# A change to a kernel

A Trainium2 kernel in raw Bass. Each change is traced through the code before it is run; then its result is given, and at the end why.

## The inputs

From the reference program:

~~~python
D_MODEL = 1024
BATCH = 1
SEQ = 1024
DEPTH = 2
CTX_LEN = 256
GRID_W = 64
N_MIXERS = 2
NA_HEADS = 16
NA_HEAD_DIM = D_MODEL // NA_HEADS
NA_WIN_ROWS = 8
NA_WIN_COLS = 16
DIFF_HEADS = 8
DIFF_HEAD_DIM = D_MODEL // (2 * DIFF_HEADS)
ROPE_THETA = 10000.0
Q_BLOCK = 128
N_EXPERTS = 16
N_GROUPS = 4
EXPERTS_PER_GROUP = N_EXPERTS // N_GROUPS
TOP_K = 2
D_EXPERT = 1024
N_MOD = 6
NORM_EPS = 1e-6
N_NA_LAYERS = (DEPTH + 1) // 2
N_DIFF_LAYERS = DEPTH // 2
kernel_name = "hybrid_natten_diffattn_grouped_moe_dit"
_drawn_inputs = setup_inputs
def setup_inputs(seed: int = 0) -> dict:
    key = jax.random.key(seed)
    ks = jax.random.split(key, 19)
    d = D_MODEL
    inv = d ** -0.5
    def normal(k, shape, std):
        return jax.random.normal(k, shape, jnp.float32) * std
    return {
        "x": normal(ks[0], (BATCH, SEQ, d), 1.0),
        "c": normal(ks[1], (BATCH, d), 1.0),
        "ctx": normal(ks[2], (BATCH, CTX_LEN, d), 1.0),
        "c_ctx": normal(ks[3], (d,), 1.0),
        "mod_w": normal(ks[4], (DEPTH, d, N_MOD * d), 0.5 * inv),
        "mod_b": normal(ks[5], (DEPTH, N_MOD * d), 0.02),
        "norm_mix": 1.0 + normal(ks[6], (DEPTH, d), 0.02),
        "norm_ffn": 1.0 + normal(ks[7], (DEPTH, d), 0.02),
        "w_qkv": normal(ks[8], (DEPTH, d, 3 * d), inv),
        "w_o": normal(ks[9], (DEPTH, d, d), inv),
        "na_rpb": normal(ks[10], (N_NA_LAYERS, NA_HEADS, 2 * NA_WIN_ROWS - 1, 2 * NA_WIN_COLS - 1), 0.1),
        "diff_lambda": normal(ks[11], (N_DIFF_LAYERS, 4, DIFF_HEAD_DIM), 0.1),
        "diff_subln": 1.0 + normal(ks[12], (N_DIFF_LAYERS, 2 * DIFF_HEAD_DIM), 0.02),
        "router_w": normal(ks[13], (d, N_EXPERTS), inv),
        "router_b": normal(ks[14], (N_EXPERTS,), 0.01),
        "expert_w_gate": normal(ks[15], (DEPTH, N_EXPERTS, d, D_EXPERT), inv),
        "expert_w_up": normal(ks[16], (DEPTH, N_EXPERTS, d, D_EXPERT), inv),
        "expert_w_down": normal(ks[17], (DEPTH, N_EXPERTS, D_EXPERT, d), D_EXPERT ** -0.5),
        "final_norm": 1.0 + normal(ks[18], (d,), 0.02),
    }
def setup_inputs(seed=0):
    import zlib
    import numpy as np
    out = dict(_drawn_inputs(seed))
    spreads = {}
    factors = {'norm_mix': 3.398, 'na_rpb': 4.908, 'diff_subln': 8.0, 'final_norm': 2.908}
    for name, (base, spread) in spreads.items():
        noise = np.random.default_rng([zlib.crc32(name.encode()), seed]).standard_normal(out[name].shape)
        drawn = base * np.exp(spread * noise) if base else spread * noise
        out[name] = jnp.asarray(drawn.astype(out[name].dtype))
    for name, factor in factors.items():
        out[name] = (out[name] * factor).astype(out[name].dtype)
    return out
~~~

## The kernel

This version passes the check below. Parts that the changes do not touch are left out, as marked.

~~~python
import math
from contextlib import ExitStack
import concourse.bass as bass
import numpy as np
from concourse import mybir
F32 = mybir.dt.float32
I32 = mybir.dt.int32
ACT = mybir.ActivationFunctionType
ALU = mybir.AluOpType
AX = mybir.AxisListType
P = 128
D = 1024
KD = D // P
SEQ, CTX = 1024, 256
LT, CT = SEQ // P, CTX // P
NT = LT + CT
NTOK = SEQ + CTX
GRID_W = 64
HALF = 512
NMOD = 6
NE, NG, EPG = 16, 4, 4
EPS = 1e-6
NEG = -1.0e30
HD = 64
SCALE = HD ** -0.5
GROUPS = D // P
WIN_ROWS, WIN_COLS = 8, 16
# ... lines 28 to 42 left out
def shape_constants():
# ... lines 44 to 55 left out
    rows = (j[None] >= rp[:, None]) & (j[None] < rp[:, None] + WIN_ROWS)
# ... lines 57 to 69 left out
    return c, np.ascontiguousarray(trig, np.float32), np.ascontiguousarray(tok, np.int32)
class Steps:
    def __init__(self, eng, sem, base=0):
        self.eng, self.sem, self.base, self.n = eng, sem, base, 0
    def then(self, ins):
        ins.then_inc(self.sem, 1)
        self.n += 1
        self.eng.wait_ge(self.sem, self.base + self.n)
def window(t):
    if t >= LT:
        return 0, 0
    return (t - 2, 5) if 2 <= t < 6 else (0, 4) if t < 2 else (4, 4)
def build(nc, a):
    out = a["out"]
    dram = lambda name, shape, dt=F32: nc.dram_tensor(name, shape, dt, kind="Internal").ap()
    mods = dram("mods", [2, 2, NMOD * D])
    toep = dram("toep", [16, GRID_W, 15, GRID_W])
    h_dram = dram("h_rows", [NTOK, D])
    idx_dram = [dram(f"slot_token{l}", [(ITEMS[l] + 1) * CAP[l], 16], I32) for l in range(2)]
    ys = dram("slot_out", [max(ITEMS[l] * CAP[l] for l in range(2)), D])
    top = ExitStack()
    seen = {}
    def unique(name):
        seen[name] = seen.get(name, 0) + 1
        return name if seen[name] == 1 else f"{name}_{seen[name]}"
    def sb(c, name, shape, dt=F32):
        return c.enter_context(nc.sbuf_tensor(unique(name), shape, dt))
    stage_sems = []
    software = {"idx_cleared", "slots_cleared", "rt_scattered", "idx_in", "x_gathered", "y_in0", "y_in1", "y_in2"}
    def sem(c, name):
        handle = nc.alloc_semaphore(name=unique(name))
        if name not in software:
            stage_sems.append(handle)
        return handle
    with top:
        x = sb(top, "x_res", [P, NT, D])
        con = sb(top, "con", [P, C_ALL])
        rows = sb(top, "rows", [P, 4, D])
# ... lines 108 to 114 left out
        ps = top.enter_context(nc.psum_tensor("ps", [P, 8 * HALF], F32))
        bank = lambda n, c0=0, c1=HALF: ps[:, n * HALF + c0:n * HALF + c1]
        ident = con[:, C_ID:C_ID + P]
        def modulation():
            with ExitStack() as c:
# ... lines 120 to 126 left out
                s_c, s_x, s_b, s_con, s_toep = (sem(c, n) for n in ("c_in", "x_in", "bias_in", "con_in", "toep_out"))
                w_in = [sem(c, f"modw_in{n}") for n in range(4)]
                s_act, s_mm, s_add, s_rows, s_out = (sem(c, n) for n in ("silu_done", "mod_mm", "mod_add", "mod_rows", "mod_out"))
                s_zero, s_idx = sem(c, "zero_set"), sem(c, "idx_cleared")
                block = c.enter_context(nc.Block())
                @block.sync
                def _(sp):
                    sp.dma_start(cc[:, 0, :], a["c"].rearrange("b (p k) -> p (b k)", k=KD)).then_inc(s_c, 16)
                    sp.dma_start(cc[:, 1, :], a["c_ctx"].rearrange("(p k) -> p k", k=KD)).then_inc(s_c, 16)
                    for l in range(2):
                        src = a["mod_w"][l].rearrange("(p k) n -> p k n", k=KD)
                        with sp.Fori(0, NP // 4) as it:
                            for s in range(4):
                                sp.wait_ge(s_mm, it * 4 + l * NP + s + 1)
                                sp.dma_start(W[:, s], src[:, :, bass.ds((it * 4 + s) * HALF, HALF)]).then_inc(w_in[s], 16)
                    for l in range(2):
                        sp.wait_ge(s_rows, 2 * l + 2)
                        sp.dma_start(mods[l], modr[:, l, :]).then_inc(s_out, 16)
                    sp.wait_ge(s_out, 32)
                @block.scalar
                def _(act):
                    act.dma_start(con[:, :], a["consts"]).then_inc(s_con, 16)
                    for l in range(2):
                        act.dma_start(modr[:, l, :], a["mod_b"][l].partition_broadcast(2)).then_inc(s_b, 16)
                        act.dma_start(gn[:, l, 0, :], a["norm_mix"][l].partition_broadcast(2)).then_inc(s_b, 16)
                        act.dma_start(gn[:, l, 1, :], a["norm_ffn"][l].partition_broadcast(2)).then_inc(s_b, 16)
                    act.wait_ge(s_c, 32)
                    nc.scalar.activation(cact[:, :, :], cc[:, :, :], ACT.Silu).then_inc(s_act, 1)
                    act.dma_start(x[:, 0:LT, :], a["x"][0].rearrange("(t p) d -> p t d", p=P)).then_inc(s_x, 16)
                    act.dma_start(x[:, LT:NT, :], a["ctx"][0].rearrange("(t p) d -> p t d", p=P)).then_inc(s_x, 16)
                    for h in range(16):
                        src = a["rpb_pad"][h]
                        src = bass.AP(src.tensor, src.offset + GRID_W - 1, [[P, 15], [-1, GRID_W], [1, GRID_W]])
                        act.dma_start(toep[h].rearrange("q r k -> r q k"), src).then_inc(s_toep, 16)
                    act.wait_ge(s_x, 32)
                    act.wait_ge(s_con, 16)
                    act.wait_ge(s_toep, 256)
                @block.tensor
                def _(pe):
                    pe.wait_ge(s_act, 1)
                    pe.sem_inc(s_mm, 4)
                    for l in range(2):
                        with pe.Fori(0, NP // 4) as it:
                            for s in range(4):
                                pe.wait_ge(w_in[s], (it + l * (NP // 4) + 1) * 16)
                                pe.wait_ge(s_add, it * 4 + l * NP + s + 1)
                                for k in range(KD):
                                    m = nc.tensor.matmul(bank(s)[0:2, :], cact[:, :, k], W[:, s, k, :],
                                                         start=k == 0, stop=k == KD - 1)
                                m.then_inc(s_mm, 1)
                @block.vector
                def _(dve):
# ... lines 179 to 195 left out
                def _(pool):
                    nc.gpsimd.memset(zero[:, :], 0).then_inc(s_zero, 1)
                    pool.wait_ge(s_zero, 1)
                    for l in range(2):
                        flat = idx_dram[l].rearrange("s n -> (s n)")
                        total = (ITEMS[l] + 1) * CAP[l] * 16
                        per = total // P
                        pool.dma_start(flat.rearrange("(p n) -> p n", p=P), zero[:, 0:per]).then_inc(s_idx, 16)
                    pool.wait_ge(s_idx, 32)
        def normed(l, mode, T, source, hT=None, rw=None, attn=None):
            with ExitStack() as c:
# ... lines 207 to 211 left out
                s_rows, s_ss, s_rstd, s_sc, s_h, s_g, s_x = (sem(c, n) for n in (
# ... lines 213 to 223 left out
                elif source == "project":
                    oT, wo, wo_in = attn
                    tmp = sb(c, "gated", [P, 4, HALF])
                    s_y = sem(c, "y_ready")
                block = c.enter_context(nc.Block())
# ... lines 229 to 231 left out
                adds = {"combine": 1, "project": 2, None: 0}[source]
# ... lines 233 to 235 left out
                at = lambda u, lag: 0 <= u - lag < T
                L_SQ, L_RS, L_SC, L_H, L_TR, L_EV, L_RT = 1, 1, 2, 2, 3, 3, 4
                @block.sync
                def _(sp):
# ... lines 240 to 250 left out
                    if mode != "mix":
                        for t in range(T):
                            sp.wait_ge(s_h, t + 1)
                            dst = out[0, t * P:(t + 1) * P, :] if mode == "final" else h_dram[t * P:(t + 1) * P, :]
# ... lines 255 to 258 left out
                def _(pe):
# ... lines 260 to 263 left out
                    def project(t):
# ... lines 265 to 297 left out
                def _(act):
                    for u in step_range:
                        if source == "combine" and at(u, 0):
                            act.wait_ge(s_in[u % 3], 32 * (u // 3 + 1))
                            nc.scalar.activation(y[:, u % 3, 0, :], y[:, u % 3, 0, :], ACT.Copy, scale=gates[:, u, 0:1]).then_inc(s_m, 1)
                        if at(u, L_SQ):
# ... lines 304 to 306 left out
                            if adds:
                                act.wait_ge(s_x, adds * (t + 1))
                            nc.scalar.activation(junk[:, :], x[:, t, :], ACT.Square, accum_out=ss[:, t:t + 1]).then_inc(s_ss, 1)
                        if mode != "final" and at(u, L_EV):
# ... lines 311 to 314 left out
                            nc.scalar.activation(hT[:, 0:4, col(t)], bank(tbank(t)).rearrange("p (k n) -> p k n", n=P),
                                                 ACT.Copy).then_inc(s_eva, 1)
                @block.vector
                def _(dve):
                    dve.wait_ge(s_rows, NROWS)
                    if source == "combine":
                        dve.wait_ge(s_gr, 16 * streams)
                    if source == "project":
                        dve.wait_ge(wo_in, 16 * (4 + streams))
                    for u in step_range:
                        if source == "combine" and at(u, 0):
                            y0, y1 = y[:, u % 3, 0, :], y[:, u % 3, 1, :]
                            dve.wait_ge(s_m, u + 1)
# ... lines 328 to 333 stand in the diff
                                dve.wait_ge(s_y, n + 1)
                                if n >= 4:
                                    dve.wait_ge(s_x, n - 3)
                                nc.vector.tensor_tensor(tmp[:, n % 4, :], bank(n % 3), rows[:, 2 if u >= LT else 3, h * HALF:(h + 1) * HALF],
                                                        ALU.mult).then_inc(s_g, 1)
                        if at(u, L_SC):
# ... lines 340 to 349 left out
                        if mode != "final" and at(u, L_EV):
# ... lines 351 to 354 left out
                            nc.vector.tensor_copy(hT[:, 4:8, col(t)], bank(tbank(t) + 1).rearrange("p (k n) -> p k n", n=P)).then_inc(s_evd, 1)
                @block.gpsimd
                def _(pool):
                    pool.wait_ge(s_rows, NROWS)
                    def gather(t):
                        if t >= 3:
                            pool.wait_ge(s_x, t - 2)
# ... lines 362 to 364 left out
                    if source == "combine":
                        gather(0)
                        gather(1)
# ... lines 368 to 379 stand in the diff
                            nc.gpsimd.tensor_scalar(std[:, t:t + 1], ss[:, t:t + 1], 1.0 / D, EPS, ALU.mult, ALU.add).then_inc(s_rstd, 1)
                            pool.wait_ge(s_rstd, 2 * t + 1)
                            nc.gpsimd.tensor_tensor(rstd[:, t:t + 1], std[:, t:t + 1], con[:, C_HALF:C_HALF + 1], ALU.pow).then_inc(s_rstd, 1)
                        if mode != "final" and at(u, L_H):
                            t = u - L_H
                            pool.wait_ge(s_sc, t + 1)
                            nc.gpsimd.tensor_tensor(hr[:, t % 3, :], hr[:, t % 3, :], ab[:, 2 * (t >= LT) + 1, :], ALU.add).then_inc(s_h, 1)
        def load_output_weights(sp, l, hT, wo_in):
            wo = a["w_o"][l].rearrange("(k p) n -> p k n", p=P)
            for k in range(0, KD, 2):
                sp.dma_start(hT[:, k:k + 2, 0:D], wo[:, k:k + 2, :]).then_inc(wo_in, 16)
            for v in range(2 if l == 0 else 1):
                sp.dma_start(rows[:, 3 - v, :], mods[l, v, 2 * D:3 * D].partition_broadcast(P)).then_inc(wo_in, 16)
# ... lines 393 to 403 stand in the diff
                rl = sb(c, "na_suminv", [P, 2])
# ... lines 405 to 412 stand in the diff
                                        "na_out_taken", "na_outT_psum", "na_outT", "na_bias_in", "na_bias_table"))
                block = c.enter_context(nc.Block())
                steps = [(t, h) for t in range(NT) for h in range(2)]
# ... lines 416 to 418 left out
                NM, NQK = len(chunks), 6
                chunk_bank = (0, 1, 2, 3, 0, 1, 4, 5, 7)
                def keys(s):
                    k0, n = window(steps[s][0])
                    return list(range(k0, k0 + n)) + list(range(LT, NT))
                def parts(s):
                    k0, n = window(steps[s][0])
# ... lines 426 to 432 left out
                S = lambda s, c0, c1: ps[:, (s % 2) * 2 * HALF + c0:(s % 2) * 2 * HALF + c1]
# ... lines 434 to 436 left out
                def _(sp):
                    src = a["w_qkv"][0].rearrange("(k p) n -> p k n", p=P)
                    tv = toep.rearrange("h q r k -> (h q) (r k)")
                    with sp.Fori(0, GROUPS) as g:
                        sp.wait_ge(s_mm, g * NM + 1)
                        for j in range(3):
                            sp.dma_start(wq[:, j], src[:, :, bass.ds(g * P + j * D, P)]).then_inc(w_in, 16)
                        sp.wait_ge(s_tab, g * 4 + 1)
                        for h in range(2):
                            for r in range(2):
                                sp.dma_start(raw[r * GRID_W:(r + 1) * GRID_W, h, :],
                                             tv[bass.ds((g * 2 + h) * GRID_W, GRID_W), (1 - r) * GRID_W:(1 - r + TABR) * GRID_W]).then_inc(s_raw, 16)
                    sp.wait_ge(s_mm, GROUPS * NM + 1)
                    load_output_weights(sp, 0, hT, wo_in)
                @block.gpsimd
                def _(pool):
                    pool.sem_inc(s_tab, 1)
                    nc.gpsimd.memset(zeros, 0.0).then_inc(s_z, 1)
                    pool.wait_ge(s_z, 1)
                    rest = ys.rearrange("(p n) (b d) -> p (n b) d", p=P, d=HALF)
                    for n in range(0, rest.shape[1], 16):
                        m = min(16, rest.shape[1] - n)
                        pool.dma_start(rest[:, n:n + m, :], zeros.unsqueeze(1).to_broadcast([P, m, HALF])).then_inc(s_cleared, 16)
                    pool.wait_ge(s_cleared, 16 * -(-rest.shape[1] // 16))
                    with pool.Fori(0, GROUPS) as g:
                        pool.wait_ge(s_raw, (g + 1) * 64)
                        pool.wait_ge(s_pre, g * NS + 1)
                        for h in range(2):
                            v = lambda z, j0, j1: z[:, h, j0 * GRID_W:j1 * GRID_W].rearrange("p (j k) -> p j k", k=GRID_W)
                            nc.gpsimd.tensor_tensor(v(ted, 0, TABR), v(raw, 0, TABR),
                                                    con[:, C_EDGE:C_INT].unsqueeze(1).to_broadcast([P, TABR, GRID_W]), ALU.add).then_inc(s_tab, 1)
                            nc.gpsimd.tensor_tensor(tin[:, h, :], raw[:, h, 2 * GRID_W:(2 + INTR) * GRID_W],
                                                    con[:, C_INT:C_P4], ALU.add).then_inc(s_tab, 1)
                @block.tensor
                def _(pe):
                    pe.sem_inc(s_mm, 1)
                    def project(g, n):
                        kind, c0, w = chunks[n]
# ... lines 475 to 477 left out
                        if 4 <= n < NQK:
                            pe.wait_ge(s_qk, g * NQK + n - 3)
                        if kind == "v":
                            for t in range(w):
                                for k in range(KD):
                                    m = nc.tensor.matmul(bank(b, t * P, (t + 1) * P), hT[:, k, (c0 + t) * P:(c0 + t + 1) * P],
                                                         wq[:, 2, k, :], start=k == 0, stop=k == KD - 1)
                        else:
                            for k in range(KD):
                                m = nc.tensor.matmul(bank(b, 0, w), wq[:, 0 if kind == "q" else 1, k, :],
                                                     hT[:, k, c0:c0 + w], start=k == 0, stop=k == KD - 1)
                        m.then_inc(s_mm, 1)
                    for n in range(NQK):
                        project(0, n)
# ... lines 492 to 508 stand in the diff
                        scores(1)
                        pe.wait_ge(s_v, g * 3 + 3)
                        if not first:
                            pe.wait_ge(s_oT, g * NT)
                        for s in range(NS):
# ... lines 514 to 535 left out
                            if s == NS - 2 and not last:
                                pe.wait_ge(s_pre, (g + 1) * NS + 1)
                                project(g + 1, 0)
                                project(g + 1, 1)
                        if not last:
                            for n in range(2, NQK):
                                project(g + 1, n)
                        pe.wait_ge(s_oT, g * NT + NT - 1)
                        out_transpose(NT - 1)
                    group(0, False, first=True)
                    with pe.Fori(1, GROUPS - 1) as g:
                        group(g, False)
                    group(GROUPS - 1, True)
# ... lines 549 to 554 stand in the diff
                            dve.wait_ge(s_mm, g * NM + NQK + n + 2)
                            nc.vector.tensor_copy(V[:, t0:t0 + w, :], bank(chunk_bank[NQK + n], 0, w * P).rearrange("p (t n) -> p t n", n=P)).then_inc(s_v, 1)
                        take_values(0)
                        dve.wait_ge(s_tab, (g + 1) * 4 + 1)
                        def soft(s):
                            t, h = steps[s]
                            k0, n = window(t)
                            dve.wait_ge(s_S, g * NS + s + 1)
# ... lines 563 to 565 left out
                            if n:
                                j0 = 2 * k0 - 2 * t + 6
                                bias = tin[:, h, :] if n == 5 else ted[:, h, j0 * GRID_W:(j0 + WIN_ROWS) * GRID_W]
                                nc.vector.tensor_tensor(pb[:, s % 3, 0:w], S(s, 0, w), bias, ALU.add).then_inc(s_rl, 1)
                            else:
                                dve.sem_inc(s_rl, 1)
                            nc.vector.tensor_copy(pb[:, s % 3, w:w + CTX], S(s, w, w + CTX)).then_inc(s_pre, 1)
# ... lines 573 to 577 left out
                        def take(s):
# ... lines 579 to 584 left out
                            nc.vector.tensor_scalar(osb[:, t % 2, h * HD:(h + 1) * HD], O(s), rl[:, s % 2:s % 2 + 1], None, ALU.mult).then_inc(s_osb, 1)
# ... lines 586 to 592 left out
                            take(s)
                @block.scalar
                def _(act):
# ... lines 596 to 603 stand in the diff
                        def exp(s):
                            w = len(keys(s)) * P
                            act.wait_ge(s_max, g * NS + s + 1)
                            nc.scalar.activation(pb[:, s % 3, 0:w], pb[:, s % 3, 0:w], ACT.Exp, bias=mx[:, s % 4:s % 4 + 1],
                                                 accum_out=ls[:, s % 4:s % 4 + 1]).then_inc(s_exp, 1)
                        def outT(t):
                            act.wait_ge(s_oTp, g * NT + t + 1)
                            nc.scalar.activation(oT[:, bass.ds(g * NTOK + t * P, P)], OT, ACT.Copy).then_inc(s_oT, 1)
                        exp(0)
                        for s in range(NS):
                            t, h = steps[s]
                            for r, (i0, i1) in enumerate(rounds(s)):
# ... lines 616 to 618 left out
                                nc.scalar.activation(pT[:, s % 2, i0 * P:i1 * P], bank(5 + r, 0, (i1 - i0) * P), ACT.Copy).then_inc(s_pT, 1)
# ... lines 620 to 633 left out
        def differential(hT, oT, wo_in):
            with ExitStack() as c:
                wq = sb(c, "df_wqkv", [P, 3, KD, P])
                qT = sb(c, "df_qT", [P, SEQ])
                kT = sb(c, "df_kT", [P, NTOK])
# ... lines 639 to 642 left out
                pT = rows[:, :, :].rearrange("p r d -> p (r d)")[:, 0:2 * NTOK].rearrange("p (b n) -> p b n", b=2)
# ... lines 644 to 655 left out
                w_in, s_mm, s_qk, s_v, s_S, s_max, s_exp, s_T, s_pT, s_o, s_cf, s_dif, s_on, s_osb, s_oTp, s_oT, s_rop, s_sin, s_cos, s_rot, s_lin, s_lam, s_half = (
# ... lines 657 to 660 left out
                block = c.enter_context(nc.Block())
                chunks = [("q", 0, 512), ("q", 512, 512), ("k", 0, 512), ("k", 512, 512), ("k", 1024, 256),
                          ("v", 0, 4), ("v", 4, 4), ("v", 8, 2)]
                NM, NQK, NROT = len(chunks), 5, 4
                parts = (((0, 0, 512), (512, 512, 512), (SEQ, SEQ, CTX)),
                         ((NTOK, SEQ, CTX), (NTOK + CTX, 0, 512), (NTOK + CTX + 512, 512, 512)))
                S = lambda m: ps[:, m * NTOK:(m + 1) * NTOK]
# ... lines 668 to 674 left out
                def _(sp):
                    sp.dma_start(trig[:, :, :], a["trig"].rearrange("p (a n) -> p a n", a=2)).then_inc(s_lin, 16)
                    sp.dma_start(lam[:, :, :], a["diff_lambda"][0].rearrange("a d -> (a d)").partition_broadcast(P)
                                 .rearrange("p (a d) -> p a d", a=4)).then_inc(s_lin, 16)
                    sp.dma_start(gsub[:, :], a["diff_subln"][0].rearrange("(p a) -> p a", a=1)).then_inc(s_lin, 16)
                    src = a["w_qkv"][1].rearrange("(k p) n -> p k n", p=P)
                    with sp.Fori(0, GROUPS) as g:
                        sp.wait_ge(s_mm, g * NM + 1)
                        for j in range(3):
                            sp.dma_start(wq[:, j], src[:, :, bass.ds(g * P + j * D, P)]).then_inc(w_in, 16)
                    sp.wait_ge(s_mm, GROUPS * NM + 1)
                    load_output_weights(sp, 1, hT, wo_in)
                @block.gpsimd
                def _(pool):
                    pool.wait_ge(s_lin, 48)
                    with pool.Fori(0, GROUPS) as g:
                        for r in range(NROT):
                            i, cols = rot(r)
                            pool.wait_ge(s_rop, g * NROT + r + 1)
                            nc.gpsimd.tensor_tensor(rq[:, i, cols], rq[:, i, cols], trig[:, 0, cols], ALU.mult).then_inc(s_cos, 1)
                        for t in range(LT):
                            pool.wait_ge(s_on, g * 4 * LT + 4 * t + 3)
                            nc.gpsimd.tensor_tensor(oss[:, 2:3], oss[:, 1:2], con[:, C_HALF:C_HALF + 1], ALU.pow).then_inc(s_on, 1)
                @block.tensor
                def _(pe):
                    pe.sem_inc(s_mm, 1)
                    def project(g, n):
                        kind, c0, w = chunks[n]
# ... lines 703 to 716 left out
                    def group(g, last, first=False):
                        for r in range(NROT):
                            i, cols = rot(r)
                            pe.wait_ge(s_qk, g * NQK + r + 1)
                            nc.tensor.matmul(bank(r), con[:, C_PERM:C_PERM + P], rq[:, i, cols],
                                             start=True, stop=True).then_inc(s_rop, 1)
                        def scores(t, m, which):
                            r = slice(m * HD, (m + 1) * HD)
                            for n in which:
                                c0, k0, w = parts[m][n]
                                mm = nc.tensor.matmul(ps[:, c0:c0 + w], qT[r, t * P:(t + 1) * P], kT[r, k0:k0 + w], start=True, stop=True)
                            return mm
# ... lines 729 to 739 stand in the diff
                        def transposes(t, r):
                            if r == 1 and t >= 2:
                                pe.wait_ge(s_oT, g * LT + t - 1)
                            if r == 2:
                                pe.wait_ge(s_pT, g * LT * NR + t * NR + 1)
                            i0, i1 = rounds[r]
                            for i in range(i0, i1):
                                mm = nc.tensor.transpose(bank(TB(r), (i - i0) * P, (i - i0 + 1) * P), pb[:, t % 2, i * P:(i + 1) * P], ident)
                            mm.then_inc(s_T, 1)
                        def pv(t, r):
                            pe.wait_ge(s_pT, g * LT * NR + t * NR + r + 1)
                            if r == 0 and t:
                                pe.wait_ge(s_on, g * 4 * LT + 4 * t - 3)
# ... lines 753 to 756 left out
                        def out_transpose(t):
                            pe.wait_ge(s_osb, g * LT + t + 1)
                            if t == LT - 1:
                                pe.wait_ge(s_oT, g * LT + t)
                            nc.tensor.transpose(OT, osb[:, t % 2, :], ident).then_inc(s_oTp, 1)
                        project(g, NQK)
                        pe.wait_ge(s_rot, g * NROT + NROT)
                        pe.wait_ge(s_qk, g * NQK + NQK)
# ... lines 765 to 768 left out
                        project(g, NQK + 1)
                        project(g, NQK + 2)
# ... lines 771 to 773 left out
                        for t in range(LT):
                            pe.wait_ge(s_dif, g * LT + t + 1)
                            transposes(t, 0)
                            transposes(t, 1)
                            pv(t, 0)
# ... lines 779 to 789 stand in the diff
                                project(g + 1, 1)
                        if not last:
                            for n in range(2, NQK):
                                project(g + 1, n)
                        out_transpose(LT - 1)
                    group(0, False, first=True)
# ... lines 796 to 798 left out
                @block.scalar
                def _(act):
                    act.wait_ge(s_lam, 2)
                    nc.scalar.activation(lams[:, 2:4], lams[:, 0:2], ACT.Exp).then_inc(s_lam, 1)
                    def take(g, n):
                        kind, c0, w = chunks[n]
                        act.wait_ge(s_mm, g * NM + n + 2)
                        dst = kT[:, c0:c0 + w] if c0 >= SEQ else rq[:, 0 if kind == "q" else 1, c0:c0 + w]
                        nc.scalar.activation(dst, bank(n, 0, w), ACT.Copy, scale=SCALE if kind == "q" else 1.0).then_inc(s_qk, 1)
                    for n in range(NQK):
                        take(0, n)
                    def group(g, last):
# ... lines 811 to 819 left out
                        def outT(t):
                            act.wait_ge(s_oTp, g * LT + t + 1)
                            act.wait_ge(s_lam, 6)
                            nc.scalar.activation(oT[:, bass.ds(g * NTOK + t * P, P)], OT, ACT.Copy, scale=gsub[:, 0:1]).then_inc(s_oT, 1)
                        def take_probs(t, r):
                            i0, i1 = rounds[r]
                            act.wait_ge(s_T, g * LT * NR + t * NR + r + 1)
                            nc.scalar.activation(pT[:, t % 2, i0 * P:i1 * P], bank(TB(r), 0, (i1 - i0) * P), ACT.Copy).then_inc(s_pT, 1)
# ... lines 828 to 850 left out
                def _(dve):
                    dve.wait_ge(s_lin, 48)
                    for n in range(2):
                        nc.vector.tensor_tensor_reduce(out=lamt[:, n, :], in0=lam[:, 2 * n, :], in1=lam[:, 2 * n + 1, :],
                                                       scale=1.0, scalar=0.0, op0=ALU.mult, op1=ALU.add,
# ... lines 856 to 859 left out
                    nc.vector.tensor_scalar(lams[:, 5:6], lams[:, 4:5], LAM_INIT, -1.0, ALU.add, ALU.mult).then_inc(s_lam, 1)
                    nc.vector.tensor_scalar(gsub[:, :], gsub[:, :], 1.0 - LAM_INIT, None, ALU.mult).then_inc(s_lam, 1)
                    dve.wait_ge(s_lam, 6)
                    with dve.Fori(0, GROUPS) as g:
                        def take_values(n):
                            kind, t0, w = chunks[NQK + n]
                            dve.wait_ge(s_mm, g * NM + NQK + n + 2)
                            nc.vector.tensor_copy(V[:, t0:t0 + w, :], bank(NQK + n, 0, w * P).rearrange("p (t n) -> p t n", n=P)).then_inc(s_v, 1)
                        for r in range(NROT):
                            i, cols = rot(r)
                            dst = (qT, kT)[i][:, cols]
                            dve.wait_ge(s_rop, g * NROT + r + 1)
                            nc.vector.tensor_tensor(dst, bank(r), trig[:, 1, cols], ALU.mult).then_inc(s_sin, 1)
                            dve.wait_ge(s_sin, g * NROT + r + 1)
                            dve.wait_ge(s_cos, g * NROT + r + 1)
                            nc.vector.tensor_tensor(dst, dst, rq[:, i, cols], ALU.add).then_inc(s_rot, 1)
                        def mxcol(t, m):
                            return slice(2 * (t % 2) + m, 2 * (t % 2) + m + 1)
                        def maximum(t, m):
                            dve.wait_ge(s_S, g * 2 * LT + 2 * t + m + 1)
                            nc.vector.tensor_reduce(mx[:, mxcol(t, m)], S(m), AX.X, ALU.max, negate=True).then_inc(s_max, 1)
                        def combine(t):
# ... lines 882 to 888 left out
                            for dst, src in ((slice(SEQ, NTOK), slice(0, CTX)), (slice(0, SEQ), slice(CTX, NTOK))):
                                last = nc.vector.scalar_tensor_tensor(out=pb[:, t % 2, dst], in0=pb[:, 2, src], scalar=cf[:, t % 2:t % 2 + 1],
                                                                      in1=pb[:, t % 2, dst], op0=ALU.mult, op1=ALU.add)
                            last.then_inc(s_dif, 1)
                        def finish(t):
                            dve.wait_ge(s_o, g * LT + t + 1)
                            nc.vector.tensor_scalar(oraw[:, t % 2, :], O, rl[:, mxcol(t, 0)], None, ALU.mult).then_inc(s_on, 1)
                        def normalise(t):
                            base = g * 4 * LT + 4 * t
                            dve.wait_ge(s_on, base + 1)
                            nc.vector.tensor_tensor_reduce(out=osq[:, :], in0=oraw[:, t % 2, :], in1=oraw[:, t % 2, :], scale=1.0,
# ... lines 900 to 906 stand in the diff
                        take_values(0)
                        maximum(0, 0)
                        maximum(0, 1)
                        take_values(1)
                        combine(0)
                        take_values(2)
                        for t in range(LT):
# ... lines 914 to 923 stand in the diff
                sp.dma_start(ring[:, q, :, 0:256], part("expert_w_gate")[:, :, q * 256:(q + 1) * 256]).then_inc(p_in[q], 16)
                sp.dma_start(ring[:, q, :, 256:512], part("expert_w_up")[:, :, q * 256:(q + 1) * 256]).then_inc(p_in[q], 16)
            else:
                sp.dma_start(ring[:, q], part("expert_w_down")[:, :, (q - 4) * HALF:(q - 3) * HALF]).then_inc(p_in[q], 16)
        def routing(l, ring, p_in):
            T = TILES[l]
            C = CAP[l]
            W = T * NE
            with ExitStack() as c:
# ... lines 933 to 938 left out
                tot, nch, cend, cbuf, base = (r(n, NE) for n in ("rt_total", "rt_chunks", "rt_end", "rt_endb", "rt_base"))
# ... lines 940 to 944 left out
                s_in, s_sig, s_ch, s_cnt, s_pos, s_tok, s_tab, s_slot = (sem(c, n) for n in (
                    "rt_in", "rt_sigmoid", "rt_chain", "rt_counted", "rt_ranked", "rt_tok_in", "rt_table_done", "rt_scattered"))
                block = c.enter_context(nc.Block())
# ... lines 948 to 950 left out
                def _(sp):
                    sp.dma_start(rb[:, :], a["router_b"].partition_broadcast(P)).then_inc(s_in, 16)
                    sp.dma_start(tok[:, :, :], a["tokens"]).then_inc(s_tok, 16)
                    for q in range(6):
                        load_piece(sp, l, ring, p_in, 0, q)
                @block.scalar
                def _(act):
                    nc.scalar.activation(sc[:, :], bank(7, 0, W), ACT.Sigmoid).then_inc(s_sig, 1)
                @block.vector
                def _(dve):
# ... lines 961 to 1017 left out
                    src, dst = cend, cbuf
                    ch.then(v.tensor_copy(nch[:, :], cend[:, :]))
                    for k in (1, 2, 4, 8):
                        ch.then(v.tensor_copy(dst[:, 0:k], src[:, 0:k]))
                        ch.then(v.tensor_tensor(dst[:, k:], src[:, k:], src[:, 0:NE - k], ALU.add))
                        src, dst = dst, src
# ... lines 1024 to 1038 left out
                def _(pe):
                    pe.wait_ge(s_ch, CH_OH[0])
                    nc.tensor.matmul(bank(6, 0, W), con[:, C_TRI:C_TRI + P], ohs[:, :], start=True, stop=False)
                    nc.tensor.matmul(bank(6, 0, W), con[:, C_ONE:C_ONE + P], cum[:, :], start=False, stop=True).then_inc(s_pos, 1)
                    nc.tensor.matmul(bank(6, 256, 256 + NE), con[:, C_ONE:C_ONE + P], tot[:, :], start=True, stop=True).then_inc(s_cnt, 1)
                @block.gpsimd
                def _(pool):
                    pool.wait_ge(s_tok, 16)
                    pool.wait_ge(s_ch, CH_SLOT[0])
                    for t in range(T):
                        for i in range(2):
                            nc.gpsimd.indirect_dma_start(out=idx_dram[l], out_offset=bass.IndirectOffsetOnAxis(slots[:, t, i:i + 1], 0),
                                                         in_=tok[:, t, :], in_offset=None).then_inc(s_slot, 16)
                    pool.wait_ge(s_slot, 16 * 2 * T)
        def experts(l, ring, p_in):
# ... lines 1054 to 1056 left out
            with ExitStack() as c:
# ... lines 1058 to 1067 left out
                block = c.enter_context(nc.Block())
# ... lines 1069 to 1073 left out
                def _(sp):
                    n = count(sp)
                    with sp.Fori(1, n) as i:
                        e = sp.value_load(table[0:1, bass.ds(i, 1)], min_val=0, max_val=NE - 1)
                        for q in range(6):
                            if q < 4:
                                sp.wait_ge(s_gu, i * 8 + 2 * q + 2)
                            else:
                                sp.wait_ge(s_y, i * 8 + 4 * (q - 4) + 4)
                            load_piece(sp, l, ring, p_in, e, q)
# ... lines 1084 to 1095 left out
                def _(pool):
                    n = count(pool)
                    pool.sem_inc(s_xt, 4)
                    gather(pool, 0)
                    with pool.Fori(0, n) as i:
                        gather(pool, i + 1)
                @block.tensor
                def _(pe):
# ... lines 1104 to 1151 left out
                def _(act):
                    n = count(act)
                    act.sem_inc(s_st, 1)
                    with act.Fori(0, n) as i:
                        for b in range(FB):
                            act.wait_ge(s_gu, i * 8 + b + 9)
                            nc.scalar.activation(sg[:, b % 2, :], gub(b, 0), ACT.Silu).then_inc(s_sg, 1)
                        for j in range(KD):
                            act.wait_ge(s_y, i * 8 + j + 9)
                            nc.scalar.activation(yT[:, j % 2, :], yb(j), ACT.Copy).then_inc(s_yT, 1)
                        act.wait_ge(s_yr, i * 2 + 3)
                        act.dma_start(ys[bass.ds(i * C, P), :], yr[:, 0, :]).then_inc(s_st, 16)
                        act.dma_start(ys[bass.ds(i * C + P, R), :], yr[0:R, 1, :]).then_inc(s_st, 16)
                    act.wait_ge(s_st, n * 32 + 1)
                    act.sem_inc(s_go, 1)
                @block.vector
                def _(dve):
                    n = count(dve)
                    dve.sem_inc(s_yr, 1)
                    def take_x(j):
                        for r in range(4):
                            dve.wait_ge(s_xt, j * 4 + r + 5)
                            nc.vector.tensor_copy(xT[:, 2 * r:2 * r + 2, :],
                                                  xtb(r).rearrange("p (k c) -> p k c", c=256)[:, :, 0:C]).then_inc(s_xT, 1)
                    take_x(0)
                    with dve.Fori(0, n) as i:
                        for b in range(FB):
                            dve.wait_ge(s_sg, i * 8 + b + 1)
                            nc.vector.tensor_tensor(aT[:, b, :], sg[:, b % 2, :], gub(b, 1), ALU.mult).then_inc(s_a, 1)
                        take_x(i + 1)
                        for h in range(2):
                            dve.wait_ge(s_yt, i * 2 + h + 1)
                            if h == 0:
                                dve.wait_ge(s_st, i * 32 + 1)
                            nc.vector.tensor_copy(yr[0:R, 1, h * HALF:(h + 1) * HALF], bank(7)[0:R, :])
                            nc.vector.tensor_copy(yr[:, 0, h * HALF:(h + 1) * HALF], bank(6)).then_inc(s_yr, 1)
        modulation()
        for l in range(2):
            with ExitStack() as c:
                hT = sb(c, "hT", [P, KD, NTOK])
                normed(l, "mix", NT, "combine" if l else None, hT=hT)
                oT = sb(c, "oT", [P, KD * NTOK])
                wo_in = sem(c, "wo_in")
                (neighbourhood if l == 0 else differential)(hT, oT, wo_in)
                rw = sb(c, "router_w", [P, KD, NE])
                normed(l, "ffn", TILES[l], "project", rw=rw, attn=(oT, hT, wo_in))
            with ExitStack() as c:
                ring = sb(c, "expert_ring", [P, 6, KD, HALF])
                p_in = [sem(c, f"piece_in{n}") for n in range(6)]
# ... lines 1201 to 1209 left out
def kernel(**inputs):
# ... lines 1211 to 1218 left out
    pad = _np.zeros((16, 15, P), _np.float32)
    pad[:, :, GRID_W - WIN_COLS:GRID_W + WIN_COLS - 1] = rpb
    host["rpb_pad"] = pad
    arrays, args = {}, {}
    for name, v in host.items():
        arrays[f"in_{name}"] = v
        args[name] = nc.dram_tensor(f"in_{name}", v.shape, _mybir.dt.from_np(v.dtype), kind="ExternalInput").ap()
    args["out"] = nc.dram_tensor("out_0", (1, SEQ, D), _mybir.dt.float32, kind="ExternalOutput").ap()
    build(nc, args)
    r = _run(nc, [arrays], core_ids=[0])
    return r.results[0]["out_0"]
~~~

## The check

Each version is built for the chip and then run in the instruction-level simulator with its race detector on. The run must end, and the outputs must be finite and agree with the reference within bounds. A version can fail by a data race, a semaphore race, a deadlock, NaN or inf, wrong values, a read of memory that it has not written, or a refusal by the build. The simulator fills memory that was never written with NaN and refuses most reads of bytes that still belong to an earlier tile.

## Change 1, to the kernel above

~~~diff
--- before.py
+++ after.py
@@ -328,6 +328,8 @@
                             nc.vector.scalar_tensor_tensor(out=y0, in0=y1, scalar=gates[:, u, 1:2], in1=y0, op0=ALU.mult, op1=ALU.add).then_inc(s_c, 1)
                             dve.wait_ge(s_c, u + 1)
                             nc.vector.tensor_tensor(y0, y0, gate[:, 1 if u >= LT else 0, :], ALU.mult).then_inc(s_g, 1)
+                            dve.wait_ge(s_g, u + 1)
+                            nc.vector.tensor_tensor(x[:, u, :], x[:, u, :], y0, ALU.add).then_inc(s_x, 1)
                         if source == "project" and at(u, 0):
                             for h in range(2):
                                 n = 2 * u + h
@@ -368,12 +370,12 @@
                     for u in step_range:
                         if source == "combine" and u + 2 < T:
                             gather(u + 2)
-                        if source and at(u, 0):
-                            for h in range(adds):
-                                n = adds * u + h
+                        if source == "project" and at(u, 0):
+                            for h in range(2):
+                                n = 2 * u + h
                                 pool.wait_ge(s_g, n + 1)
-                                xs = x[:, u, h * (D // adds):(h + 1) * (D // adds)]
-                                nc.gpsimd.tensor_tensor(xs, xs, y[:, u % 3, 0, :] if source == "combine" else tmp[:, n % 4, :], ALU.add).then_inc(s_x, 1)
+                                xs = x[:, u, h * HALF:(h + 1) * HALF]
+                                nc.gpsimd.tensor_tensor(xs, xs, tmp[:, n % 4, :], ALU.add).then_inc(s_x, 1)
                         if at(u, L_RS):
                             t = u - L_RS
                             pool.wait_ge(s_ss, t + 1)
@@ -393,11 +395,11 @@
         def neighbourhood(hT, oT, wo_in):
             with ExitStack() as c:
                 wq = sb(c, "na_wqkv", [P, 3, KD, P])
-                qT = sb(c, "na_qT", [P, NTOK])
+                qT = sb(c, "na_qT", [P, 2, NTOK])
                 kT = sb(c, "na_kT", [P, NTOK])
                 V = sb(c, "na_V", [P, NT, P])
                 pb = sb(c, "na_probs", [P, 3, 7 * P])
-                pT = sb(c, "na_probsT", [P, 2, 7 * P])
+                pT = rows[:, 0:2, 0:7 * P]
                 osb = sb(c, "na_out", [P, 2, P])
                 mx = sb(c, "na_negmax", [P, 4])
                 ls = sb(c, "na_sum", [P, 4])
@@ -405,8 +407,8 @@
                 raw = sb(c, "bias_raw", [P, 2, TABR * GRID_W])
                 tin = sb(c, "bias_interior", [P, 2, INTR * GRID_W])
                 ted = sb(c, "bias_edge", [P, 2, TABR * GRID_W])
-                zeros = rows[:, 0, 0:HALF]
-                s_z, s_cleared = sem(c, "zeros_set"), sem(c, "slots_cleared")
+                zeros = rows[:, 3, 0:HALF]
+                s_z, s_qz, s_cleared = sem(c, "zeros_set"), sem(c, "na_q_zeros"), sem(c, "slots_cleared")
                 w_in, s_mm, s_qk, s_v, s_S, s_pre, s_max, s_exp, s_T, s_pT, s_o, s_rl, s_osb, s_oTp, s_oT, s_raw, s_tab = (
                     sem(c, n) for n in ("na_w_in", "na_projected", "na_qk_taken", "na_v_taken", "na_scores", "na_biased",
                                         "na_max", "na_exp", "na_transposed", "na_probsT_ready", "na_pv", "na_inverse",
@@ -492,17 +494,18 @@
                     def group(g, last, first=False):
                         def scores(s):
                             t, h = steps[s]
-                            r = slice(h * HD, (h + 1) * HD)
                             if s >= 2:
                                 pe.wait_ge(s_pre, g * NS + s)
                             for c0, w, k0 in parts(s):
-                                m = nc.tensor.matmul(S(s, c0, c0 + w), qT[r, t * P:(t + 1) * P], kT[r, k0:k0 + w], start=True, stop=True)
+                                m = nc.tensor.matmul(S(s, c0, c0 + w), qT[:, h, t * P:(t + 1) * P], kT[:, k0:k0 + w], start=True, stop=True)
                             m.then_inc(s_S, 1)
                         def out_transpose(t):
                             pe.wait_ge(s_osb, g * NS + 2 * t + 2)
                             nc.tensor.transpose(OT, osb[:, t % 2, :], ident).then_inc(s_oTp, 1)
                         project(g, NQK)
                         pe.wait_ge(s_qk, g * NQK + NQK)
+                        if first:
+                            pe.wait_ge(s_qz, 2)
                         scores(0)
                         project(g, NQK + 1)
                         project(g, NQK + 2)
@@ -549,6 +552,8 @@
                 @block.vector
                 def _(dve):
                     dve.sem_inc(s_pre, 1)
+                    nc.vector.memset(qT[HD:P, 0, :], 0.0).then_inc(s_qz, 1)
+                    nc.vector.memset(qT[0:HD, 1, :], 0.0).then_inc(s_qz, 1)
                     with dve.Fori(0, GROUPS) as g:
                         def take_values(n):
                             kind, t0, w = chunks[NQK + n]
@@ -596,8 +601,12 @@
                     def take(g, n):
                         kind, c0, w = chunks[n]
                         act.wait_ge(s_mm, g * NM + n + 2)
-                        nc.scalar.activation((qT if kind == "q" else kT)[:, c0:c0 + w], bank(chunk_bank[n], 0, w), ACT.Copy,
-                                             scale=SCALE if kind == "q" else 1.0).then_inc(s_qk, 1)
+                        b = chunk_bank[n]
+                        if kind == "q":
+                            nc.scalar.activation(qT[0:HD, 0, c0:c0 + w], bank(b, 0, w)[0:HD], ACT.Copy, scale=SCALE)
+                            nc.scalar.activation(qT[HD:P, 1, c0:c0 + w], bank(b, 0, w)[HD:P], ACT.Copy, scale=SCALE).then_inc(s_qk, 1)
+                        else:
+                            nc.scalar.activation(kT[:, c0:c0 + w], bank(b, 0, w), ACT.Copy).then_inc(s_qk, 1)
                     for n in range(NQK):
                         take(0, n)
                     def group(g, last):
@@ -729,11 +738,12 @@
                         def scores_first(t):
                             if t:
                                 pe.wait_ge(s_exp, g * 2 * LT + 2 * t - 1)
-                            scores(t, 0, (0, 1))
+                            scores(t, 0, (0,))
                         def scores_rest(t):
                             if t:
                                 pe.wait_ge(s_exp, g * 2 * LT + 2 * t)
                             scores(t, 0, (2,)).then_inc(s_half, 1)
+                            scores(t, 0, (1,))
                             pe.wait_ge(s_half, g * LT + t + 1)
                             scores(t, 1, (0,)).then_inc(s_S, 1)
                             scores(t, 1, (1, 2)).then_inc(s_S, 1)
@@ -779,11 +789,11 @@
                             transposes(t, 2)
                             pv(t, 1)
                             pv(t, 2)
+                            if t:
+                                out_transpose(t - 1)
                             if t + 2 < LT:
                                 scores_first(t + 2)
                                 scores_rest(t + 2)
-                            if t:
-                                out_transpose(t - 1)
                             if t == LT - 2 and not last:
                                 pe.wait_ge(s_exp, (g + 1) * (2 * LT))
                                 project(g + 1, 0)
@@ -900,7 +910,8 @@
                                                            scalar=0.0, op0=ALU.mult, op1=ALU.add, accum_out=oss[:, 0:1]).then_inc(s_on, 1)
                             dve.wait_ge(s_on, base + 2)
                             nc.vector.tensor_scalar(oss[:, 1:2], oss[:, 0:1], 1.0 / P, EPS, ALU.mult, ALU.add).then_inc(s_on, 1)
-                            dve.wait_ge(s_on, base + 4)
+                        def scale_out(t):
+                            dve.wait_ge(s_on, g * 4 * LT + 4 * t + 4)
                             if t >= 2:
                                 dve.wait_ge(s_oTp, g * LT + t - 1)
                             nc.vector.tensor_scalar(osb[:, t % 2, :], oraw[:, t % 2, :], oss[:, 2:3], None, ALU.mult).then_inc(s_osb, 1)
@@ -914,10 +925,13 @@
                             if t + 1 < LT:
                                 maximum(t + 1, 0)
                                 maximum(t + 1, 1)
+                            if t:
+                                scale_out(t - 1)
                             finish(t)
                             if t + 1 < LT:
                                 combine(t + 1)
                             normalise(t)
+                        scale_out(LT - 1)
         def load_piece(sp, l, ring, p_in, e, q):
             part = lambda n: a[n].rearrange("l e d f -> (l e d) f")[bass.ds((e + l * NE) * D, D), :].rearrange("(k p) f -> p k f", p=P)
             if q < 4:
~~~

### Trace

**Step 1. Hunks in order.**
- `normed`, vector: the combine path gains `tensor_tensor(x[:, u, :], x[:, u, :], y0, ALU.add).then_inc(s_x, 1)` behind a wait on `s_g`.
- `normed`, gpsimd: the combine add goes away; the project add stays with constant bounds.
- `neighbourhood` buffers: `qT` becomes [P, 2, NTOK], `pT` becomes `rows[:, 0:2, 0:7 * P]`, `zeros` moves to row 3, and `s_qz` is new.
- `scores` contracts 128 partitions; PE waits `s_qz` 2 in the first group; DVE clears two half-blocks of `qT`; ACT `take` writes q in two pieces.
- `differential`, PE: piece 1 of map 0 moves from `scores_first` to `scores_rest`; `out_transpose(t - 1)` moves ahead of the scores for t+2.
- `differential`, DVE: the tail of `normalise` becomes `scale_out`, one trip later, using `oss`, `oraw`, `osb`, `s_on`, `s_oTp`.

**Step 2. Combine add on DVE.** With adds = 1, the old and new code both give `s_x` one increment per u, so ACT's `act.wait_ge(s_x, adds * (t + 1))` keeps its meaning. DVE trip u: the gate product increments `s_g` to u+1, `dve.wait_ge(s_g, u + 1)` closes the same-engine read of `y0`, then the add runs. Could a gather overwrite y too soon? `gather(3)` waits `s_x` 1, which is the add of u = 0, the last reader of slot 0. The read of `y1` precedes it behind `s_c`. That wait protects all three slots.

**Step 3. Cycle between Pool and DVE?** Pool trip u starts `gather(u + 2)`, waiting `s_x` u, the DVE add of trip u-1. That add needs ACT's scaling of u-1, hence gather u-1, issued in Pool trip u-3. Preceding DVE work in trip u-2 includes the scaling of token tile u-4, whose rstd Pool makes in trip u-3. At u = 1 the wait is for the add of tile 0, whose gather comes before the loop. Each dependency points to an earlier trip, so the ring is open. The project branch has n = 2u+h as before.

**Step 4. Space and aliasing in `neighbourhood`.** `qT` grows by 5120 bytes per partition and the old `pT` released 2*896*4 = 7168, so the total falls. Does `pT` in rows 0 and 1 meet another writer? `load_output_weights` for l = 0 writes rows 3 and 2 only, `zeros` is row 3, and the `normed` block has ended. Disjoint bytes.

**Step 5. `zeros` in row 3 against the gate load.** Now the same row receives `mods` after `sp.wait_ge(s_mm, GROUPS * NM + 1)`. Are the clearing DMAs finished reading? Pool waits `s_cleared` in full before its loop, and only then raises `s_tab` beyond 1. Sync in trip g = 1 waits `s_tab` 5, in trip 7 waits 29, before reaching the load. The memset itself is behind `s_z`. Thus `sp.wait_ge(s_tab, g * 4 + 1)` orders the overwrite.

**Step 6. Values of the padded scores.** Head 0 uses `qT[:, 0]`: partitions 0–63 from ACT, 64–127 from `memset(qT[HD:P, 0, :], 0.0)`. Head 1 is the mirror image. All 1280 columns of each are covered: memsets take the full width, and q chunks before `project(g, NQK)` are taken under `s_qk` g*6+6. `kT` is written on all 128 partitions, so the other head's finite keys are multiplied by zero. The 128-term sum equals the old 64-term sum. Operands start at partition 0, and both pieces of `take` keep input and output on the same partitions.

**Step 7. Signals for those writes.** The memsets give `s_qz` 2 with no preceding wait other than a `sem_inc`, and PE waits 2 in group 0; the Fori groups follow on PE's own stream, so the bytes stay zero because ACT writes only the other halves. The first ACT q piece has no increment. The PSUM page of the Trainium skill calls ScalarE a strict FIFO queue, and the second piece's increment fires on its own completion. Both are ordinary activations of equal width w, in queue order; `s_qk` on the second therefore stands for both, and the count stays six per group. Overwriting q for g+1 needs `s_mm` of a projection that PE issues after `pe.wait_ge(s_pre, (g + 1) * NS + 1)`, whose value requires every score of group g to be biased. So old readers have finished.

**Step 8. Reordered differential scores.** Map 0 is columns 0, 512, 1024 (banks 0, 1, half of 2); map 1 begins at 1280 in bank 2. The danger is two row tiles (partitions 0–63 and 64–127) in bank 2 together. The order is now (0), (2) with `s_half`, (1), wait `s_half`, map 1 piece (0). Piece (2) is complete before the other row tile enters bank 2; piece (1) may still be running, but in bank 1. Does `s_S` on map 1 piece (0) still cover piece (1)? The TensorE page states that MATMULs start and end in program order, even across tiles, so it does. Piece (1) moves later and gains a stronger `s_exp` wait, which cannot expose an old reader.

**Step 9. `scale_out` and `oss`.** Trip t = 0: finish raises `s_on` to 1, normalise to 2 and 3, Pool to 4. Trip 1: `scale_out(0)` waits 4, then finish makes 5. Trip 7: `scale_out(6)` waits 28, finish gives 29, and after the loop `scale_out(7)` waits 32. No increment of trip t can fill the earlier wait, since finish follows it. Can Pool overwrite `oss[:, 2:3]` under the delayed read? Pool needs 4t+3, produced by DVE after that read. `oraw` has two slots and `scale_out(t - 1)` precedes `finish(t)`. `normalise(t)` rewrites `oss[:, 1:2]` after Pool's read, closed by the `s_on` 4t wait.

**Step 10. Moved `out_transpose`: deadlock or overwrite?** PE trip t waits `s_osb` g*8+t, made by DVE trip t after `maximum(t + 1, 1)`. Those scores were issued in PE trip t-1 (or before the loop for t = 0). `scale_out(t - 1)` waits `s_oTp` g*8+t-2, out_transpose(t-3), done in PE trip t-2. At t = 7 `scale_out(6)` needs out_transpose(4) from trip 5. The final one needs out_transpose(5) from trip 6. OT's previous contents were taken under `pe.wait_ge(s_oT, g * LT + t - 1)` in `transposes(t, 1)`, and `pv(t, 2)` waited `s_pT` for the last read of the transposed probabilities. The bank definitions of `O` and `OT` are left out; the old code also issued this transpose without waiting on `finish(t)`, notably at t = 6 and 7, where no scores lie between and the order is unchanged. ACT's loop is left out as well, but `scale_out(t - 1)` depends directly on DVE, Pool and an older transpose.

**Step 11. Forecast.** No fault is established. The riskiest new access is the shared `oss`/`osb` path through the delayed scaling, closed by `dve.wait_ge(s_on, g * 4 * LT + 4 * t + 4)` ahead of the next finish. Residual doubt lies in the unprinted bank definitions and ACT loop. The version is expected to pass.

Verdict before the run: it passes the check (chance of passing: 86 in 100).

### Result

The version passed the check.

## Why change 1 passed

A near version failed with a data race:

~~~text
RaceCondition: Serialization hazard (Pool instruction with Q7 core 0 writing SBUF partitions 64-79 then Pool instruction with Q7 core 4 writing SBUF partitions 64-79): the earlier instruction is Pool instruction #39 and engine Pool is only synchronized with Pool instructions through #38 when the current instruction issues; two Q7 cores both reading, or both writing, the same 16 SBUF partitions at the same time can corrupt data and hang the Pool engine (seen on trn2 hardware). Make the Pool engine wait for the earlier instruction's completion before it issues the current one.
Earlier instruction:
[cut]
~~~

From that version to this one (the hunks that bear on the fault; 6 others are left out):

~~~diff
--- before.py
+++ after.py
@@ -455,6 +454,4 @@
                 def _(pool):
                     pool.sem_inc(s_tab, 1)
-                    nc.gpsimd.memset(qT[HD:P, 0, :], 0.0).then_inc(s_qz, 1)
-                    nc.gpsimd.memset(qT[0:HD, 1, :], 0.0).then_inc(s_qz, 1)
                     nc.gpsimd.memset(zeros, 0.0).then_inc(s_z, 1)
                     pool.wait_ge(s_z, 1)
@@ -556,4 +553,6 @@
                 def _(dve):
                     dve.sem_inc(s_pre, 1)
+                    nc.vector.memset(qT[HD:P, 0, :], 0.0).then_inc(s_qz, 1)
+                    nc.vector.memset(qT[0:HD, 1, :], 0.0).then_inc(s_qz, 1)
                     with dve.Fori(0, GROUPS) as g:
                         def take_values(n):
~~~

The easiest thing to break is the new zero padding of `qT`: two half-partition memsets that must finish before the padded scores read them. They stand on the vector engine, with `pe.wait_ge(s_qz, 2)` under `if first:` ordering the first read. Pool's block then has, after `pool.sem_inc(s_tab, 1)`, the one memset of `zeros`, followed by `pool.wait_ge(s_z, 1)`.

The near version ran both `qT` memsets on Pool, ahead of the `zeros` memset, with no wait between the three. Pool cores count from the operand's start partition. `qT[HD:P, 0, :]` starts at 64, so core 0 writes partitions 64–79. The `zeros` memset covers 128 partitions from 0, so core 4 writes 64–79. `qT[0:HD, 1, :]` from 0 needs only cores 0 to 3, so the message's pair is likely the first `qT` memset and the `zeros` memset; the message does not name it. The bytes differ, but the rule, stated by the message, is about two cores writing the same 16 partitions. The `s_z` wait follows the `zeros` memset, and the `s_qz` increments held PE, not Pool. Moving the two memsets removes the mixed start partitions from that run of Pool instructions.

On a chip. No chip run of this version is shown, and a pass in the simulator leaves that open.

The trace in hindsight. The forecast was right. Step 7 decided the padding: it tied the two `s_qz` increments to PE's wait of 2. It did not ask why the memsets are on the vector engine; the Pool core map, which failed the near version, is absent from the trace. Recounted and correct: 5120 and 7168 bytes, `s_tab` 5 and 29, `s_on` 28, 29 and 32, bank 2 for the start of map 1 at column 1280. Step 10 rested on left-out bank definitions for `O` and `OT` and on the unprinted scalar loop; the pass settles those doubts for the simulator only. Step 7's claim that the second query copy's increment covers the first rested on queue order; the simulator accepted it.

To carry over. When partial-partition memsets are added next to other Pool instructions, map cores from each operand's start partition and, where two different cores write the same 16 partitions, even if the bytes are disjoint, require a Pool wait or an explicit drain between them, or move the memsets to another engine as here.
